# A change to a kernel

A Trainium2 kernel in raw Bass for eight cores. Each change is traced through the code before it is run; then its result is given, and at the end why.

## The inputs

From the reference program:

~~~python
D_MODEL = 1024
BATCH = 8
SEQ = 2048
DEPTH = 2
DEC_BATCH = 1
DEC_SEQ = 16384
CHUNK = 128
D_A = D_MODEL // 2
A_HEAD_DIM = 128
A_HEADS = D_A // A_HEAD_DIM
D_B = D_MODEL // 2
B_GROUP_DIM = 128
B_GROUPS = D_B // B_GROUP_DIM
D_PROJ_AB = 2 * D_A + D_B
D_MIX_AB = D_A + D_B
D_C = D_MODEL
CONV_W = 3
D_FF = ((8 * D_MODEL // 3 + 127) // 128) * 128
N_EVEN = (DEPTH + 1) // 2
N_ODD = DEPTH // 2
EPS = 1e-6
def setup_inputs(seed: int = 0) -> dict:
    key = jax.random.key(seed)
    ks = jax.random.split(key, 20)
    f32 = jnp.float32
    nrm = lambda k, shape, scale: jax.random.normal(k, shape, f32) * scale
    return {
        "x_prompt": jax.random.normal(ks[0], (BATCH, SEQ, D_MODEL), f32),
        "x_sample": jax.random.normal(ks[1], (DEC_BATCH, DEC_SEQ, D_MODEL), f32),
        "norm_mix": 1.0 + nrm(ks[2], (DEPTH, D_MODEL), 0.02),
        "w_in_ab": nrm(ks[3], (N_EVEN, D_MODEL, D_PROJ_AB), D_MODEL ** -0.5),
        "sgu_gain": 1.0 + nrm(ks[4], (N_EVEN, A_HEADS, A_HEAD_DIM), 0.02),
        "w_s": nrm(ks[5], (N_EVEN, A_HEADS, CHUNK, CHUNK), CHUNK ** -0.5),
        "b_s": 1.0 + nrm(ks[6], (N_EVEN, A_HEADS, CHUNK), 0.02),
        "w_out_ab": nrm(ks[7], (N_EVEN, D_MIX_AB, D_MODEL), D_MIX_AB ** -0.5),
        "w_in_c": nrm(ks[8], (N_ODD, D_MODEL, 3 * D_C), D_MODEL ** -0.5),
        "conv_w_c": nrm(ks[9], (N_ODD, CONV_W, D_C), CONV_W ** -0.5),
        "conv_b_c": nrm(ks[10], (N_ODD, D_C), 0.02),
        "w_out_c": nrm(ks[11], (N_ODD, D_C, D_MODEL), D_C ** -0.5),
        "norm_ffn": 1.0 + nrm(ks[12], (DEPTH, D_MODEL), 0.02),
        "w_up": nrm(ks[13], (DEPTH, D_MODEL, 2 * D_FF), D_MODEL ** -0.5),
        "ffn_conv_w": nrm(ks[14], (DEPTH, CONV_W, 2 * D_FF), CONV_W ** -0.5),
        "ffn_conv_b": nrm(ks[15], (DEPTH, 2 * D_FF), 0.02),
        "w_down": nrm(ks[16], (DEPTH, D_FF, D_MODEL), D_FF ** -0.5),
        "final_norm": 1.0 + nrm(ks[17], (D_MODEL,), 0.02),
    }
~~~

## The kernel

This version passes the check below. Parts that the changes do not touch are left out, as marked.

~~~python
import numpy as np
import ml_dtypes
import concourse.bass as bass
import concourse.mybir as mybir
from concourse.bass_utils import run_bass_kernel_spmd
F32 = mybir.dt.float32
BF16 = mybir.dt.bfloat16
AF = mybir.ActivationFunctionType
ALU = mybir.AluOpType
AX = mybir.AxisListType
NPBF = ml_dtypes.bfloat16
D = 1024
# ... lines 13 to 18 left out
TW = 412
# ... lines 20 to 25 left out
HC = 6
EPS = 1e-6
SLABS = ("p", "s")
NST = 3
NBF = 6
# ... lines 31 to 34 left out
for _k in ([("wf", j) for j in range(4)] + [("wv", j) for j in range(4)] + [("wu", j) for j in range(4)]
           + [("wfT", g) for g in range(4)] + [("oab", o) for o in range(8)]
           + [("oc", o) for o in range(8)] + [("cin", j, x) for j in range(8) for x in range(3)]
           + [("up", l, i, x) for l in range(2) for i in range(NFC) for x in range(2)]
           + [("dn", l, g, o) for l in range(2) for g in range(3) for o in range(8)]
           + [("dl", l, h) for l in range(2) for h in range(4)] + [("edg", x) for x in range(2)]):
# ... lines 41 to 51 left out
def build_program():
# ... lines 53 to 76 left out
    WST = [nc.alloc_sbuf_tensor("WST%d" % i, [128, 1024], F32) for i in range(NST)]
    WBF = [nc.alloc_sbuf_tensor("WBF%d" % i, [128, 1024], BF16) for i in range(NBF)]
    SCR = nc.alloc_sbuf_tensor("SCR", [128, 17408 + 12 * TW], BF16)
# ... lines 80 to 99 left out
    BIG = BR[:, :].rearrange("p (c n) -> p c n", c=8)
# ... lines 101 to 105 left out
    SQ = SCR[:, 17408:17408 + 8 * TW].rearrange("p (c n) -> p c n", c=8)
    RS2 = [f32_of(SCR, 17408 + (8 + 2 * i) * TW, TW) for i in range(2)]
    CG, CV, SG = [[f32_of(SCR, 2 * CW * (3 * x + i), CW) for i in range(3)] for x in range(3)]
    HT = [f32_of(SCR, 18 * CW + 2 * TW * i, TW) for i in range(8 - HC)]
    XA = [f32_of(SCR, 9216 + 2048 * i, 1024) for i in range(2)]
    XH = [SCR[:, 13312 + 1024 * i:14336 + 1024 * i] for i in range(2)]
    ZB = [SCR[:, 15360 + 1024 * i:16384 + 1024 * i] for i in range(2)]
    WVU = SCR[:, 0:8192].rearrange("p (w c n) -> p w c n", w=2, c=8)
    TAB = SCR[:, 8192:16384].rearrange("p (t b k) -> p t b k", t=4, b=4)
    PB = [SCR[:, 8192 + 4096 * i:12288 + 4096 * i].rearrange("p (c r k) -> p c r k", c=8, r=2) for i in range(2)]
    T1 = f32_of(SCR, 16384, 512)
    PP = [SCR[:, 17408 + 2048 * i:19456 + 2048 * i] for i in range(2)]
    LOOP = {"p": (BR, 4 * W), "s": (SCR, 8192)}
# ... lines 119 to 121 left out
    YR = [SCR[:, 2048 * i:2048 * i + 2048].rearrange("p (b k) -> p b k", b=4) for i in range(4)]
# ... lines 123 to 131 left out
    wplan, wat = [], {}
    def plan(key, unit, ncols):
        n = sum(1 for w in wplan if w[3] is not None)
        wat[key] = len(wplan)
        wplan.append((key, UNITS[unit], ncols, None if key[0] in ("wv", "wu", "edg") else n))
# ... lines 137 to 140 left out
    def plan_ffn(s, l):
        for g in range(4):
            for n, i in enumerate(GROUPS[g]):
                for x in range(2):
                    plan(("up", s, l, i, x), ("up", l, i, x), 1024)
                if g and n == 1:
                    for o in range(8):
                        plan(("dn", s, l, g - 1, o), ("dn", l, g - 1, o), 768)
        for h in range(4):
            plan(("dl", s, l, h), ("dl", l, h), 1024)
    FRONT_UNITS = {"p": ("wv", "wu", "wf"), "s": ("wfT", "wv", "wu")}
    for s in SLABS:
# ... lines 153 to 155 left out
        if s == "s":
            for x in range(2):
                plan(("edg", s, x), ("edg", x), 1024)
        plan_lin("oab", s)
        plan_ffn(s, 0)
        for j in range(8):
            for x in range(3):
                plan(("cin", s, j, x), ("cin", j, x), 1024)
        plan_lin("oc", s)
        plan_ffn(s, 1)
    NW = len(wplan)
    by_slot = {w[3]: w[0] for w in wplan if w[3] is not None}
    def wslot(key):
        return WBF[wplan[wat[key]][3] % NBF]
# ... lines 170 to 174 left out
    def first_ups(l):
        f = [("up", l, 0, t) for t in range(3)]
        more = [("up", l, 1, t) for t in range(3)]
        for t in (3, 4):
            more += [("up", l, 0, t), ("up", l, 1, t)]
        return f, more
    def lin_to_norm(c, n, m):
        out = [("lin", (c, 0), o, t) for o in range(8) for t in range(3)]
        out += [("mask", m, 0), ("sq", n, 0)]
        hq = []
        for o in range(8):
            for t in (3, 4):
                out.append(("lin", (c, 1), o, t))
                out += hq[:2 if o < 7 else 4]
                del hq[:2 if o < 7 else 4]
            if o in (0, 3, 6):
                k = o // 3
                out += [("ns", n, k), ("rs", n, k)]
                if k < 2:
                    out.append(("sq", n, k + 1))
                hq = [("h", n, k, ch) for ch in range(8)]
        return out + hq + [("sq", n, 3), ("mask", m, 1)]
    def down_to_norm(l, n, m):
        out = []
        for t in range(5):
            for o in range(8):
                out.append(("lin", ("dl", l), o, t))
# ... lines 202 to 209 left out
            if t < 4:
                out.append(("sq", n, t))
        return out
    def ffn_steps(l, first_done):
        out = []
        for g in range(4):
            for k, i in enumerate(GROUPS[g]):
                out += [("up", l, i, t) for t in range(5) if not (first_done and i < 2)]
                if g and k == 1:
                    out += [("lin", ("dn", l, g - 1), o, t) for o in range(8) for t in range(5)]
        return out
    def with_sq4(x, n):
        k = x.index(("rs", n, 3))
        return x[:k + 1] + [("sq", n, 4)] + x[k + 1:]
# ... lines 224 to 230 left out
        for n, st in enumerate(base):
# ... lines 232 to 235 left out
    def uv_tile(s, T):
        nq = UVT[s][T][1]
        out = [("vv", T, 0)]
        before = T > 0
# ... lines 240 to 243 left out
        if before:
            out.append(("sp", T - 1, pq - 1))
            out += [("gt", T - 1, o) for o in range(4)]
# ... lines 247 to 257 left out
    def uv_end(s):
        T = len(UVT[s]) - 1
        nq = UVT[s][T][1]
        return [("sp", T, nq - 2), ("sp", T, nq - 1)] + [("gt", T, o) for o in range(4)]
    def front_p():
        out = [("sq", 4, 0)] + root(0) + [("sq", 4, 1)] + hs(0) + root(1) + [("sq", 4, 2)] + hs(1)
        out += root(2) + [("sq", 4, 3)] + spread(uv_tile("p", 0), hs(2))
        out += root(3) + [("sq", 4, 4)] + spread(uv_tile("p", 1), hs(3))
# ... lines 266 to 278 left out
    def front_s():
        out = [("wp", g, k) for g in range(4) for k in range(4)]
        for G in range(8):
            for p in range(8):
                j = 8 * G + p
                out.append(("zb", j))
# ... lines 285 to 290 left out
        out += [("sq", 4, 5), ("zp", 7)] + root(5) + [("sq", 4, 0)] + hs(5) + root(0) + [("sq", 4, 1)] + hs(0)
        out += root(1) + [("sq", 4, 2)] + root(2) + [("sq", 4, 3)] + spread(uv_tile("s", 0), hs(1) + hs(2))
        out += root(3) + [("sq", 4, 4)] + spread(uv_tile("s", 1), hs(3))
        out += root(4) + spread(uv_tile("s", 2), hs(4)) + uv_tile("s", 3) + uv_tile("s", 4) + uv_end("s")
        return out + [("hz",)]
    def after_front():
# ... lines 297 to 300 left out
        out += with_sq4(norm_tail([("mc", 0, t) for t in range(3)], [("mc", 0, 3), ("mc", 0, 4)], 0), 0)
        out += [("mc", j, t) for j in range(1, 8) for t in range(5)]
# ... lines 303 to 306 left out
        for t in (3, 4):
            out += [("ns", 3, t), ("rs", 3, t)]
            if t == 3:
                out.append(("sq", 3, 4))
            out += [("h", 3, t, c) for c in range(8)]
        return out
    A_SHARE = {"up": 0.9, "dn": 0.7, "mc": 2.9}
    def with_first_stage(steps):
        def room(st):
            if st[0] == "up" and st[2] >= 2:
                return A_SHARE["up"]
            if st[0] == "lin" and st[1][0] == "dn":
                return A_SHARE["dn"]
            if st[0] == "mc" and st[1] >= 1:
                return A_SHARE["mc"]
# ... lines 322 to 324 left out
        for st in steps:
            out.append(st)
            have += room(st)
            while u < 128 and have >= (u + 0.5) * per:
# ... lines 329 to 337 left out
    every_lin = every("lin")
    every_up = every("up")
    every_mc = every("mc")
    every_ns = every("ns")
    every_vv = every("vv")
    every_gt = every("gt")
# ... lines 344 to 350 left out
    S_pool0 = Sig(nc, "pool_memsets", range(6))
# ... lines 352 to 355 left out
    S_win = [Sig(nc, "weights_in%d" % m, range(m, NW, NST), 16) for m in range(NST)]
    S_wbf = Sig(nc, "weights_cast", [k for k in range(NW) if wplan[k][0][0] != "edg"])
# ... lines 358 to 367 left out
    S_gb = Sig(nc, "gate_bias", every("gt"))
    S_gt = Sig(nc, "gate_done", every("gt"))
# ... lines 370 to 410 left out
    S_hd = Sig(nc, "h_low_chunks", every_ns)
    S_hp = Sig(nc, "h_high_chunks", [k for k in every_ns if k[2] < 5])
    S_hg = Sig(nc, "h_high_gain", [k for k in every("h") if k[3] >= HC and k[2] < 5])
# ... lines 414 to 439 left out
    def last_user(key):
        if key[0] == "wf":
            return S_fm[3, 3]
        if key[0] == "wfT":
            return S_wpm[key[2], 3]
        if key[0] == "up":
            return (S_ug, S_uv)[key[4]][(*key[1:4], 4)]
        if key[0] == "cin":
            return S_qm[(*key[1:3], 4)]
        if key[0] == "dn":
            return S_lm[key[1], key[0:1] + key[2:4], key[4], 4]
        if key[0] == "dl":
            return S_lm[key[1], ("dl", key[2]), 2 * key[3] + 1, 4]
        return S_lm[key[1], (key[0], key[2]), key[3], 2 if key[2] == 0 else 4]
    def lin_weight(s, c, o):
        if c[0] == "dn":
            g = GROUPS[c[2]]
            return ("dn", s, c[1], c[2], o), [(i % 8, slice(k * 128, (k + 1) * 128)) for k, i in enumerate(g)]
        if c[0] == "dl":
            b = 128 * (o % 2)
            return ("dl", s, c[1], o // 2), [(i % 8, slice(k * 256 + b, k * 256 + b + 128)) for k, i in enumerate(GROUPS[3])]
        return (c[0], s, c[1], o), [(k, slice(k * 128, (k + 1) * 128)) for k in range(8)]
    lin_bank = {k: n % 6 for n, k in enumerate(every_lin)}
    def x_ready(s, n, t):
# ... lines 464 to 470 left out
        c = [("oab", 0 if t < 3 else 1), ("dl", 0), ("oc", 0 if t < 3 else 1), ("dl", 1)][m]
# ... lines 472 to 478 left out
    def sp_program(e):
        nxt = {"k": 0}
        def weights_to(k):
            while nxt["k"] <= min(k, NW - 1):
                kk = nxt["k"]
                m = kk % NST
                if kk >= NST:
                    if wplan[kk - NST][0][0] == "edg":
                        e.wait_ge(*S_hd["s", 4, 5])
                    else:
                        e.wait_ge(*S_wbf[kk - NST])
                n = wplan[kk][2]
                e.dma_start(out=WST[m][:, 0:n], in_=wpack[wplan[kk][1], :, 0:n]).then_inc(S_win[m].s, 16)
                nxt["k"] += 1
        def x_tile(s, t):
            t0, tn = TT[t]
            if s == "p":
                lo, hi = max(t0, HALO), min(t0 + tn, HALO + 2048)
                e.dma_start(out=X[:, :, lo:hi], in_=xt[s][:, :, lo - HALO:hi - HALO]).then_inc(S_xin[t].s, 16)
            else:
                e.wait_ge(*S_yst[t]["p"])
                e.dma_start(out=X[:, :, t0:t0 + tn], in_=xt[s][:, :, t0:t0 + tn]).then_inc(S_xin[t].s, 16)
        x_tile("p", 0)
        consts = [(gvec[:, :], gvec_d.rearrange("p a b -> p (a b)")), (gain[:, :], gain_d[:, :]),
                  (T1, wsT_d.rearrange("q h p -> q (h p)")), (bias[:, :], bias_d.rearrange("p a b -> p (a b)")),
                  (ccw[:, :], ccw_d.rearrange("p a b -> p (a b)")), (ccb[:, :], ccb_d[:, :]),
                  (fcw[:, :], fcw_d.rearrange("p l a b -> p (l a b)")), (fcb[:, :], fcb_d.rearrange("p l b -> p (l b)")),
                  (CDt[:, :], CD_d.rearrange("p a b -> p (a b)")), (WAt[:, :], WA_d[:, :]),
                  (maskt["p"][:, :], maskd["p"].rearrange("p c m -> p (c m)")),
                  (maskt["s"][:, :], maskd["s"].rearrange("p c m -> p (c m)"))]
        for dst, src in consts:
            e.dma_start(out=dst, in_=src).then_inc(S_const.s, 16)
        x_tile("p", 1)
        weights_to(2)
        x_tile("p", 2)
        weights_to(wat["wv", "p", 3] + 1)
        x_tile("p", 3)
        weights_to(wat["wu", "p", 3])
        x_tile("p", 4)
        e.dma_start(out=SCR[:, 8192:16384], in_=TAB_d[:, :]).then_inc(S_tab.s, 16)
        weights_to(wat["dl", "p", 1, 3])
        e.wait_ge(*S_uv["p", 1, NFC - 1, 4])
        e.dma_start(out=MB, in_=MB_d[:, :]).then_inc(S_mb.s, 16)
        weights_to(wat["wfT", "s", 3])
        e.wait_ge(*S_lm["p", ("dl", 1), 7, 4])
        e.wait_ge(S_zst[0].s, S_zst[0].end)
        e.wait_ge(S_zst[1].s, S_zst[1].end)
        for j in range(NPAIR):
            if j >= 8:
                e.wait_ge(*S_zbm[j - 4])
            elif j >= 4:
                e.wait_ge(*S_zhm[j - 4])
            e.dma_start(out=ZR[j % 4], in_=Zd[j:j + 65:64, 0:128, :].rearrange("r s c -> s r c")).then_inc(S_z[j % 4].s, 16)
            if j == 6:
                weights_to(wat["wu", "s", 3])
            if j in (16, 24, 32, 40, 48):
                x_tile("s", (j - 16) // 8)
        weights_to(wat["dl", "s", 1, 3])
# ... lines 537 to 542 stand in the diff
            if key is None:
                return
            m, nout = up_no[key], CT[key[3]][2]
            e.wait_ge(*S_cgc[key])
            e.activation(out=SG[m % 3][:, 0:nout], in_=CG[m % 3][:, 0:nout], func=AF.Silu).then_inc(S_sg.s, 1)
            late["silu"] = None
        def square(s, n, t):
            tn = norm_cols(t)
            i = ns_no[s, n, t]
            if i:
                e.wait_ge(*S_nmm[every_ns[i - 1]])
            if t == 5:
                for x in range(2):
                    kk = wat["edg", s, x]
                    e.wait_ge(*S_win[kk % NST][kk])
                    ins = e.activation(out=SQ[:, :, 125 * x:125 * x + 125], in_=edge(x), func=AF.Square)
                ins.then_inc(S_nsq.s, 1)
                return
            e.wait_ge(*x_ready(s, n, t))
            if (s, n, t) == ("p", 4, 0):
                e.wait_ge(*S_pool0[5])
            t0 = TT[t][0]
            e.activation(out=SQ[:, :, 0:tn], in_=X[:, :, t0:t0 + tn], func=AF.Square).then_inc(S_nsq.s, 1)
        def inverse_root(s, n, t):
            tn = norm_cols(t)
            i = ns_no[s, n, t]
            R = RS2[i % 2][:, 0:tn]
            e.wait_ge(*S_nmm[s, n, t])
            if i >= 2:
                e.wait_ge(*S_hd[every_ns[i - 2]])
                if every_ns[i - 2][2] < 5:
                    e.wait_ge(*S_hp[every_ns[i - 2]])
            e.activation(out=R, in_=bank(6, tn), func=AF.Ln, bias=epsT[:, 0:1], scale=float(1.0 / D)).then_inc(S_nln.s, 1)
            e.wait_ge(*S_nln[s, n, t])
            e.activation(out=R, in_=R, func=AF.Exp, scale=-0.5).then_inc(S_nrs.s, 1)
        def up(s, l, i, t):
            key = (s, l, i, t)
            m = up_no[key]
            b, nout = 2 * (m % 3), CT[t][2]
            fw = fcw[:, l * 132:(l + 1) * 132].rearrange("p (a b) -> p a b", a=3)
            fb = fcb[:, l * 44:(l + 1) * 44]
            e.wait_ge(*S_ug[key])
            if m >= 3:
                e.wait_ge(*S_sg[every_up[m - 3]])
            e.activation(out=CG[m % 3][:, 0:nout], in_=PS[:, b * 512 + 1:b * 512 + 1 + nout], func=AF.Identity,
                         bias=fb[:, i:i + 1], scale=fw[:, 1, i:i + 1]).then_inc(S_cga.s, 1)
            silu()
            j = NFC + i
            e.wait_ge(*S_uv[key])
            if m >= 3:
                e.wait_ge(*S_gm[every_up[m - 3]])
            e.activation(out=CV[m % 3][:, 0:nout], in_=PS[:, b * 512 + 513:b * 512 + 513 + nout], func=AF.Identity,
                         bias=fb[:, j:j + 1], scale=fw[:, 1, j:j + 1]).then_inc(S_cva.s, 1)
            late["silu"] = key
        def mixer_c(s, j, t):
# ... lines 598 to 603 left out
            e.copy(out=CV[sl][:, 0:hn], in_=bank(b, hn)).then_inc(S_qt.s, 1)
# ... lines 605 to 609 left out
        def v_chunk(s, T, i):
            m = vv_no[s, T, i]
            e.wait_ge(*S_vm[s, T, i])
            if m >= 2:
                e.wait_ge(*S_vn[every_vv[m - 2]])
            e.activation(out=VV[s][m % 2], in_=bank(1 + m % 2), func=AF.Gelu_apprx_tanh).then_inc(S_vg.s, 1)
            e.wait_ge(*S_vg[s, T, i])
            if m >= 3:
                e.wait_ge(*S_sp[every_vv[m - 3]])
            e.activation(out=VN[s][m % 3], in_=VV[s][m % 2], func=AF.Square, scale=float(128 ** -0.5)).then_inc(S_vsq.s, 1)
        def u_chunk(s, T, o):
            n = 128 * UVT[s][T][1]
            e.wait_ge(*S_um[s, T, o])
            if T:
                e.wait_ge(*S_gt[s, T - 1, o])
            e.activation(out=UU[s][o][:, 0:n], in_=bank(0, n), func=AF.Gelu_apprx_tanh).then_inc(S_ug0.s, 1)
        def copy_f(nb, q):
            if q >= 2:
                e.wait_ge(*S_fm[nb, q])
                if nb:
                    e.wait_ge(*S_rx[nb - 1, 2 * q - 3])
                else:
                    e.wait_ge(*S_gt["p", 3, q - 2])
                e.copy(out=FC[q - 2], in_=bank(4 * (nb % 2) + q)).then_inc(S_fc.s, 1)
        def radix(nb):
            e.wait_ge(*S_rx[nb, 3])
            e.activation(out=YN[:, nb, :], in_=YR[3][:, nb, :], func=AF.Copy, scale=-1.0).then_inc(S_yn.s, 1)
        def d4(g, b):
            if b % 2 == 0:
                e.wait_ge(*S_dm[g, b])
                if g >= 2:
                    e.wait_ge(*S_cm[g - 2, 3])
                e.copy(out=PP[g % 2][:, 512 * b:512 * b + 512], in_=bank(b)).then_inc(S_dea.s, 1)
        def c4(g, b):
            if b == 0:
                e.wait_ge(*S_cm[g, b])
                e.copy(out=BIG[:, 4 + g, 3:1024:4], in_=PS[:, 2048:2304])
                e.copy(out=BIG[:, 4 + g, 2047:1026:-4], in_=PS[:, 2304:2560]).then_inc(S_cea.s, 1)
            if b == 2:
                e.wait_ge(*S_cm[g, b])
                e.copy(out=BIG[:, 4 + g, 4:2049:4], in_=bank(6)).then_inc(S_cea.s, 1)
        def fold(g, k):
            if k % 2 == 0:
                e.wait_ge(*S_wpm[g, k])
                for x in range(2):
                    c = 2 * k + x
                    ins = e.activation(out=WP[:, c, :, g * 128:(g + 1) * 128], in_=fold_out(g, k, x), func=AF.Copy,
                                       scale=gvec[:, 32 + c:33 + c])
                ins.then_inc(S_wpa.s, 1)
        def stage_b(j):
# ... lines 660 to 665 stand in the diff
        def halo_b(j):
            if j == 3:
                e.wait_ge(*S_zhm[3])
                e.copy(out=phb[:, :], in_=bank(3, 128)).then_inc(S_zhe.s, 1)
        def halo_p():
            e.wait_ge(*S_hpm[0])
            v = PS[:, 1792:1824].rearrange("p (g j x) -> p g j x", g=4, j=4)
            e.copy(out=BIG[:, 4:8, 2051:2054], in_=v[:, :, 0:3, 0]).then_inc(S_hpe.s, 1)
            e.copy(out=BIG[:, 4:8, 0:3], in_=v[:, :, 3:0:-1, 1]).then_inc(S_hpe.s, 1)
        def stage_p(G):
            e.wait_ge(*S_zpm[G, 0])
            stage_p_evict(e.copy, G, 0).then_inc(S_zpa.s, 1)
        def a_load(u):
            if u < 2:
                e.wait_ge(*S_dm[3, 3])
            else:
                e.wait_ge(*S_an[u - 2])
            e.dma_start(out=XA[u % 2], in_=xas[u]).then_inc(S_xa[u % 2].s, 16)
        def a_square(u):
            if u == 0:
                a_load(0)
                a_load(1)
            e.wait_ge(*S_xa[u % 2][u])
            if u >= 2:
                e.wait_ge(*S_am[u - 2])
            e.activation(out=XH[u % 2], in_=XA[u % 2], func=AF.Square, scale=float(D ** -0.5),
                         accum_out=stat[:, 16 + u % 4:17 + u % 4]).then_inc(S_as.s, 1)
        def stage_a(u):
            e.wait_ge(*S_am[u])
            if u >= 2:
                e.wait_ge(*S_zst[u % 2][u - 2])
            e.copy(out=ZB[u % 2], in_=PS[:, 3072:4096]).then_inc(S_ae.s, 1)
            if u + 2 < 128:
                a_load(u + 2)
            e.wait_ge(*S_ae[u])
            e.dma_start(out=Zd[:, u, :], in_=ZB[u % 2]).then_inc(S_zst[u % 2].s, 16)
# ... lines 702 to 711 stand in the diff
                    square(s, *st[1:])
                elif st[0] == "rs":
                    inverse_root(s, *st[1:])
                elif st[0] == "vv":
                    v_chunk(s, *st[1:])
                elif st[0] == "uu":
                    u_chunk(s, *st[1:])
                elif st[0] == "ff":
                    copy_f(*st[1:])
                elif st[0] == "rx":
                    radix(*st[1:])
                elif st[0] == "d4":
                    d4(*st[1:])
                elif st[0] == "c4":
                    c4(*st[1:])
                elif st[0] == "wp":
                    fold(*st[1:])
                elif st[0] == "zb":
                    stage_b(*st[1:])
                elif st[0] == "zh":
                    halo_b(*st[1:])
                elif st[0] == "zp":
                    stage_p(*st[1:])
                elif st[0] == "hp":
                    halo_p()
                elif st[0] == "asq":
                    a_square(*st[1:])
                elif st[0] == "sa":
                    stage_a(*st[1:])
    def edge(x):
        kk = wat["edg", "s", x]
        return WST[kk % NST][:, 0:1000].rearrange("p (c n) -> p c n", c=8)
    def fold_out(g, k, x):
        b = (4 * g + k) % 6
        return PS[:, b * 512 + 256 * x:b * 512 + 256 * x + 256].rearrange("p (r k) -> p r k", r=2)
    def stage_b_out(j):
        return bank(j % 3).rearrange("p (c r k) -> p c r k", c=8, r=2)
    def stage_p_evict(copy, G, h):
        b = 4 + 2 * (G % 2) + h
        v = bank(b).rearrange("p (g j x k) -> p g k j x", g=2, j=8, x=2)
        dst = BIG[:, 4 + 2 * h:6 + 2 * h, 3:2051].rearrange("p g (k n) -> p g k n", n=128)
        copy(out=dst[:, :, :, 8 * G:8 * G + 8], in_=v[:, :, :, :, 0])
        if G:
            return copy(out=dst[:, :, :, 128 - 8 * G:120 - 8 * G:-1], in_=v[:, :, :, :, 1])
        copy(out=dst[:, :, :, 127:120:-1], in_=v[:, :, :, 1:8, 1])
        return copy(out=dst[:, :, :, 64], in_=v[:, :, :, 0, 1])
    def dve_program(e):
        def linear(s, c, o, t):
            key = (s, c, o, t)
            t0, tn = TT[t]
# ... lines 762 to 764 left out
        def mask(s, m, side):
            lo = 0 if side == 0 else W - 3
            c = [("oab", side), ("dl", 0), ("oc", side), ("dl", 1)][m]
# ... lines 768 to 770 left out
        def normed(s, n, t, c):
# ... lines 772 to 775 left out
            if t == 5:
# ... lines 777 to 780 left out
                if c == 7:
                    ins.then_inc(S_hd.s, 1)
                return
            if c >= HC:
# ... lines 785 to 787 left out
            if c == HC - 1:
                ins.then_inc(S_hd.s, 1)
        def up(s, l, i, t):
# ... lines 791 to 854 left out
            e.wait_ge(*S_sp[s, T, nq - 1])
            e.wait_ge(*S_ug0[s, T, o])
            k = gt_no[s, T, o]
            if k:
                e.wait_ge(*S_gt[every_gt[k - 1]])
            e.scalar_tensor_tensor(out=T1[:, 0:n].rearrange("p (q k) -> p q k", q=nq),
                                   in0=bank(GB[o], n).rearrange("p (q k) -> p q k", q=nq), scalar=gain[:, o:o + 1],
                                   in1=bias[:, 128 * o:128 * o + 128].rearrange("p (x k) -> p x k", x=1
                                                                               ).to_broadcast([128, nq, 128]),
                                   op0=ALU.mult, op1=ALU.add).then_inc(S_gb.s, 1)
            e.wait_ge(*S_gb[s, T, o])
            e.tensor_tensor(out=BIG[:, o, lo:hi], in0=T1[:, i0:i0 + hi - lo], in1=UU[s][o][:, i0:i0 + hi - lo],
                            op=ALU.mult).then_inc(S_gt.s, 1)
        def radix(nb):
            b = 4 * (nb % 2)
            y0, y2, yb, yd = [y[:, nb, :] for y in YR]
            e.wait_ge(*S_fc[nb, 2])
            if nb:
                e.wait_ge(*S_rx[nb - 1, 5])
            e.tensor_tensor(out=TA, in0=bank(b), in1=FC[0], op=ALU.add).then_inc(S_rx.s, 1)
            e.tensor_tensor(out=yb, in0=bank(b), in1=FC[0], op=ALU.subtract).then_inc(S_rx.s, 1)
            e.wait_ge(*S_fc[nb, 3])
            e.tensor_tensor(out=TC, in0=bank(b + 1), in1=FC[1], op=ALU.add).then_inc(S_rx.s, 1)
            e.tensor_tensor(out=yd, in0=bank(b + 1), in1=FC[1], op=ALU.subtract).then_inc(S_rx.s, 1)
            e.wait_ge(*S_rx[nb, 2])
            e.tensor_tensor(out=y0, in0=TA, in1=TC, op=ALU.add).then_inc(S_rx.s, 1)
            e.tensor_tensor(out=y2, in0=TA, in1=TC, op=ALU.subtract).then_inc(S_rx.s, 1)
        def d4(g, b):
            if b % 2 == 1:
                e.wait_ge(*S_dm[g, b])
                if g >= 2:
                    e.wait_ge(*S_cm[g - 2, 3])
                e.tensor_copy(out=PP[g % 2][:, 512 * b:512 * b + 512], in_=bank(b)).then_inc(S_ded.s, 1)
        def c4(g, b):
            if b == 1:
                e.wait_ge(*S_cm[g, b])
                e.tensor_copy(out=BIG[:, 4 + g, 5:1026:4], in_=PS[:, 2560:2816])
                e.tensor_copy(out=BIG[:, 4 + g, 2049:1028:-4], in_=PS[:, 2816:3072]).then_inc(S_ced.s, 1)
            if b == 3:
                e.wait_ge(*S_cm[g, b])
                e.tensor_copy(out=BIG[:, 4 + g, 2050:5:-4], in_=bank(7)).then_inc(S_ced.s, 1)
        def fold(g, k):
            if k % 2 == 1:
                e.wait_ge(*S_wpm[g, k])
                for x in range(2):
                    c = 2 * k + x
                    ins = e.tensor_scalar(out=WP[:, c, :, g * 128:(g + 1) * 128], in0=fold_out(g, k, x),
                                          scalar1=gvec[:, 32 + c:33 + c], scalar2=None, op0=ALU.mult)
                ins.then_inc(S_wpd.s, 1)
        def stage_b(j):
# ... lines 905 to 910 stand in the diff
        def stage_p(G):
            e.wait_ge(*S_zpm[G, 1])
            stage_p_evict(e.tensor_copy, G, 1).then_inc(S_zpd.s, 1)
        e.wait_ge(S_const.s, S_const.end)
        e.tensor_copy(out=wsT[:, :], in_=T1).then_inc(S_wsT.s, 1)
        e.wait_ge(*S_pool0[5])
        for s in SLABS:
            for st in STEPS[s]:
                if st[0] in ("gt", "sp") and late["v"] is not None:
                    v_scale(*late["v"])
                if st[0] == "up":
                    up(s, *st[1:])
                elif st[0] == "lin":
                    linear(s, *st[1:])
                elif st[0] == "mc":
                    mixer_c(s, *st[1:])
                elif st[0] == "h":
                    normed(s, *st[1:])
                elif st[0] == "mask":
                    mask(s, *st[1:])
                elif st[0] == "vv":
                    v_chunk(s, *st[1:])
                elif st[0] == "gt":
                    gate(s, *st[1:])
                elif st[0] == "rx":
                    radix(*st[1:])
                elif st[0] == "d4":
                    d4(*st[1:])
                elif st[0] == "c4":
                    c4(*st[1:])
                elif st[0] == "wp":
                    fold(*st[1:])
                elif st[0] == "zb":
                    stage_b(*st[1:])
                elif st[0] == "zp":
                    stage_p(*st[1:])
    GB = (3, 4, 5, 7)
    def gain_tile(s, n, c):
        if n < 4:
            return HT[c - HC]
        last = wplan[wat["wf" if s == "p" else "wfT", s, 3]][3]
        return WBF[(last + 1 + c - HC) % NBF][:, 0:2 * TW].bitcast(F32)
    def norm_out(n, t, c):
        t0, tn = TT[t]
        if n == 3:
# ... lines 956 to 992 stand in the diff
            if s == "p":
                e.wait_ge(*S_fm[3, 3])
            e.memset(H[:, :, 0:1], 0.0).then_inc(S_hz.s, 1)
            e.memset(H[:, :, 2055:2056], 0.0).then_inc(S_hz.s, 1)
        def normed(s, n, t, c):
            if c < HC or t == 5:
                return
# ... lines 1000 to 1005 stand in the diff
            e.wait_ge(*S_hg[key])
            e.wait_ge(*S_nrs[s, n, t])
            ins = e.tensor_tensor(out=norm_out(n, t, c), in0=tmp,
                                  in1=RS2[ns_no[s, n, t] % 2][:, 0:tn], op=ALU.mult)
            if c == 7:
                ins.then_inc(S_hp.s, 1)
        def store(s, t):
            t0, tn = TT[t]
            lo, hi = max(t0, HALO), min(t0 + tn, HALO + 2048)
            e.wait_ge(*S_hd[s, 3, t])
            e.wait_ge(*S_hp[s, 3, t])
            e.dma_start(out=yout[s][:, :, lo - HALO:hi - HALO], in_=X[:, :, lo:hi]).then_inc(S_yst[t].s, 16)
        def gated(s, l, i, t):
            key = (s, l, i, t)
            m = up_no[key]
            h0, hn, nout = CT[t]
            if t == 0 and i >= 8:
                e.wait_ge(*S_lm[s, ("dn", l, (i - 8) // 6), 7, 4])
            e.wait_ge(*S_sg[key])
            e.wait_ge(*S_cvc[key])
            e.tensor_tensor(out=BIG[:, i % 8, h0:h0 + nout], in0=SG[m % 3][:, 0:nout], in1=CV[m % 3][:, 0:nout],
                            op=ALU.mult).then_inc(S_gm.s, 1)
        def v_chunk(s, T, i):
            m = vv_no[s, T, i]
            ms, rs = stat[:, 4 * (m % 2):4 * (m % 2) + 4], stat[:, 8 + 4 * (m % 2):12 + 4 * (m % 2)]
            e.wait_ge(*S_vms[s, T, i])
            if m >= 2:
                e.wait_ge(*S_vn[every_vv[m - 2]])
            e.tensor_scalar(out=rs, in0=ms, scalar1=EPS, scalar2=None, op0=ALU.add).then_inc(S_vep.s, 1)
            e.wait_ge(*S_vep[s, T, i])
            e.tensor_tensor(out=rs, in0=rs, in1=halfT[:, 0:4], op=ALU.pow).then_inc(S_vrs.s, 1)
        def a_norm(u):
            ms, rs = stat[:, 16 + u % 4:17 + u % 4], stat[:, 20 + u % 4:21 + u % 4]
            e.wait_ge(*S_as[u])
            e.tensor_scalar(out=rs, in0=ms, scalar1=EPS, scalar2=None, op0=ALU.add).then_inc(S_aep.s, 1)
            e.wait_ge(*S_aep[u])
            e.tensor_tensor(out=rs, in0=rs, in1=halfT[:, 0:1], op=ALU.pow).then_inc(S_ars.s, 1)
            e.wait_ge(*S_ars[u])
            e.tensor_scalar(out=XH[u % 2], in0=XA[u % 2], scalar1=rs, scalar2=None, op0=ALU.mult).then_inc(S_an.s, 1)
        def ff_halo():
            e.wait_ge(*S_dm[3, 3])
            e.memset(BIG[:, 4:8, 0:3], 0.0).then_inc(S_bz.s, 1)
            e.memset(BIG[:, 4:8, 2051:2054], 0.0).then_inc(S_bz.s, 1)
        e.memset(X[:, :, 0:3], 0.0).then_inc(S_pool0.s, 1)
        e.memset(X[:, :, 2051:2054], 0.0).then_inc(S_pool0.s, 1)
        e.memset(onesb[:, :], 1.0).then_inc(S_pool0.s, 1)
        e.memset(epsT[:, :], EPS).then_inc(S_pool0.s, 1)
# ... lines 1053 to 1074 stand in the diff
                    edges(s)
                elif st[0] == "asq":
                    a_norm(*st[1:])
    def pe_program(e):
        bank_free = {b: S_pool0[5] for b in range(8)}
        def linear(s, c, o, t):
            key = (s, c, o, t)
            t0, tn = TT[t]
            b = lin_bank[key]
            wkey, rows = lin_weight(s, c, o)
            e.wait_ge(*S_wbf[wat[wkey]])
            e.wait_ge(*bank_free[b])
            if c[0] in ("dn", "dl") and o == 0 and t == 0:
                e.wait_ge(*S_gm[s, c[1], GROUPS[3 if c[0] == "dl" else c[2]][-1], 4])
            if c == ("oab", 0) and o == 0 and t == 0:
                e.wait_ge(*S_gt[s, len(UVT[s]) - 1, 3])
                if s == "p":
                    e.wait_ge(*S_cea[3, 2])
                    e.wait_ge(*S_ced[3, 3])
                    e.wait_ge(*S_bz[1])
                else:
                    e.wait_ge(*S_zpa[7])
                    e.wait_ge(*S_zpd[7])
                    e.wait_ge(*S_hpe[1])
            if c == ("oc", 0) and o == 0 and t == 0:
                e.wait_ge(*S_qo[s, 7, 4])
            for j, (r, w) in enumerate(rows):
                ins = e.matmul(bank(b, tn), lhsT=wslot(wkey)[:, w], rhs=BIG[:, r, t0:t0 + tn],
                               start=(j == 0), stop=(j == len(rows) - 1))
            ins.then_inc(S_lm.s, 1)
            bank_free[b] = S_le[key]
        def norm_sum(s, n, t):
            tn = norm_cols(t)
            e.wait_ge(*S_nsq[s, n, t])
            e.wait_ge(*bank_free[6])
            for c in range(8):
                ins = e.matmul(bank(6, tn), lhsT=onesb[:, :], rhs=SQ[:, c, 0:tn], start=(c == 0), stop=(c == 7))
            ins.then_inc(S_nmm.s, 1)
            bank_free[6] = S_nln[s, n, t]
        def h_ready(s, n, t):
            e.wait_ge(*S_hd[s, n, t])
            e.wait_ge(*S_hp[s, n, t])
            if t == 0 and n == 1:
                e.wait_ge(*S_hz[s, 1])
        def up(s, l, i, t):
            key = (s, l, i, t)
            h0, hn, nout = CT[t]
            if i == 0:
                h_ready(s, 1 + l, t)
            for x, done in ((0, S_ug), (1, S_uv)):
                b = 2 * (up_no[key] % 3) + x
                wkey = ("up", s, l, i, x)
                e.wait_ge(*S_wbf[wat[wkey]])
# ... lines 1128 to 1133 left out
        def mixer_c(s, j, t):
# ... lines 1135 to 1138 left out
            for x, (lo, n) in enumerate([(h0, hn), (h0, hn), (h0 + 1, nout)]):
                b = 3 * (mc_no[key] % 2) + x
                wkey = ("cin", s, j, x)
                e.wait_ge(*S_wbf[wat[wkey]])
# ... lines 1143 to 1149 left out
        def v_chunk(s, T, i):
# ... lines 1151 to 1153 left out
            if i == 0:
                for t in range(UVN[s][T] + 1):
                    h_ready(s, 4, t)
                if s == "s":
                    e.wait_ge(*S_hd[s, 4, 5])
                e.wait_ge(*S_wbf[wat["wu", s, 3]])
# ... lines 1160 to 1185 left out
        def project_f(nb, q):
# ... lines 1187 to 1189 left out
            for c in range(8):
                key = ("wf", "p", c // 2)
                if nb == 0 and q == 0:
                    e.wait_ge(*S_wbf[wat[key]])
# ... lines 1194 to 1237 left out
        def fold(g, k):
            b = (4 * g + k) % 6
            e.wait_ge(*S_wbf[wat["wfT", "s", g]])
            e.wait_ge(*bank_free[b])
            for x in range(2):
                c = 2 * k + x
                ins = e.matmul(PS[:, b * 512 + 256 * x:b * 512 + 256 * x + 256],
                               lhsT=wslot(("wfT", "s", g))[:, c * 128:(c + 1) * 128], rhs=CDt[:, 0:256], start=True, stop=True)
# ... lines 1246 to 1300 left out
        e.wait_ge(*S_pool0[5])
        for s in SLABS:
            for st in STEPS[s]:
                if st[0] == "up":
                    up(s, *st[1:])
                elif st[0] == "lin":
                    linear(s, *st[1:])
                elif st[0] == "mc":
# ... lines 1309 to 1317 left out
                elif st[0] == "gt":
# ... lines 1319 to 1325 left out
                elif st[0] == "wp":
                    fold(*st[1:])
                elif st[0] == "zb":
# ... lines 1329 to 1364 left out
def _mb(core):
# ... lines 1366 to 1369 left out
    def put(dst, j, x, k):
        a = 2 * np.pi * np.mod(s1 * np.mod(k, S_S), S_S) / S_S
        cos, sin = np.cos(a) / np.sqrt(float(S_S)), np.sin(a) / np.sqrt(float(S_S))
        if j == 0:
            dst[:, x, 0, x], dst[:, x, 1, x] = cos, sin
        else:
            sg = 1.0 if x == 0 else -1.0
            dst[:, 0, 0, x], dst[:, 0, 1, x] = cos, sin
            dst[:, 1, 0, x], dst[:, 1, 1, x] = -sg * sin, sg * cos
# ... lines 1379 to 1390 left out
def _pack(w_in_ab, w_out_ab, w_in_c, w_out_c, w_up, w_down):
# ... lines 1392 to 1395 left out
    for j in range(4):
        rows = w_in_ab[256 * j:256 * j + 256]
        put(("wu", j), rows[:, 0:512])
        put(("wv", j), rows[:, 512:1024])
        put(("wf", j), rows[:, 1024:1536])
        put(("wfT", j), np.ascontiguousarray(w_in_ab[:, 1024 + 128 * j:1152 + 128 * j].T))
    for j in range(8):
        put(("oab", j), w_out_ab[:, 128 * j:128 * j + 128])
        put(("oc", j), w_out_c[:, 128 * j:128 * j + 128])
        for x, lo in enumerate((1024, 2048, 0)):
            put(("cin", j, x), w_in_c[:, lo + 128 * j:lo + 128 * j + 128])
    for l in range(2):
        for i in range(NFC):
            for x in range(2):
                put(("up", l, i, x), w_up[l][:, x * DFF + 128 * i:x * DFF + 128 * i + 128])
        for g in range(3):
            rows = w_down[l][GROUPS[g][0] * 128:(GROUPS[g][-1] + 1) * 128]
            for o in range(8):
                put(("dn", l, g, o), rows[:, 128 * o:128 * o + 128])
        rows = w_down[l][GROUPS[3][0] * 128:(GROUPS[3][-1] + 1) * 128]
        for h in range(4):
            put(("dl", l, h), rows[:, 256 * h:256 * h + 256])
    return out
_CACHE = {}
def kernel(x_prompt, x_sample, norm_mix, w_in_ab, sgu_gain, w_s, b_s, w_out_ab,
           w_in_c, conv_w_c, conv_b_c, w_out_c, norm_ffn, w_up, ffn_conv_w, ffn_conv_b, w_down, final_norm):
    f32 = np.float32
    A = lambda a: np.ascontiguousarray(np.asarray(a, dtype=f32))
# ... lines 1424 to 1429 left out
    wp = _pack(A(w_in_ab)[0], A(w_out_ab)[0], A(w_in_c)[0], A(w_out_c)[0], A(w_up), A(w_down))
# ... lines 1431 to 1446 left out
    for j in range(NCORE):
# ... lines 1448 to 1451 left out
        wj = wp.copy()
        for x, lo in enumerate((0, 2179)):
            wj[UNITS["edg", x], :, 0:1000] = chunks(ext[lo:lo + 125]).reshape(128, 1000)
# ... lines 1455 to 1469 left out
~~~

## The check

Each version is built for the chip and then run in the instruction-level simulator with its race detector on. The run must end, and the outputs must be finite and agree with the reference within bounds. A version can fail by a data race, a semaphore race, a deadlock, NaN or inf, wrong values, a read of memory that it has not written, or a refusal by the build. The simulator fills memory that was never written with NaN and refuses most reads of bytes that still belong to an earlier tile. The race detector takes semaphore waits and drains, with what follows from them, as order. Queue order serves between TensorE's matmuls and transposes, except in the row-tile case below; on another engine it does not order a compute instruction's write after an earlier compute instruction's read, whatever the distance. It also counts as data races, when nothing orders them, two engines on one PSUM bank and 32-partition quadrant, reads included; two matmuls from different row tiles of one tiling mode into one bank and quadrant; and two Pool instructions in which different Q7 cores both read or both write the same 16 partitions, the cores being counted from each operand's start partition. A wait on an engine's compute instruction covers its earlier compute instructions. Most reads of SBUF or PSUM bytes last written under another tensor's name are refused, padding included.

## Change 1, to the kernel above

~~~diff
--- before.py
+++ after.py
@@ -537,6 +537,37 @@
         for t in range(5):
             e.wait_ge(S_yst[t].s, S_yst[t].end)
     def act_program(e):
+        nxt = {"k": 0}
+        def cast_to(k):
+            while nxt["k"] <= min(k, NW - 1):
+                kk = nxt["k"]
+                key, unit, n, slot = wplan[kk]
+                nxt["k"] += 1
+                if key[0] == "edg":
+                    continue
+                e.wait_ge(*S_win[kk % NST][kk])
+                if key[0] in ("wv", "wu"):
+                    w = 0 if key[0] == "wv" else 1
+                    dst = SCR[:, 4096 * w + 1024 * key[2]:4096 * w + 1024 * key[2] + 1024]
+                else:
+                    if slot >= NBF:
+                        e.wait_ge(*last_user(by_slot[slot - NBF]))
+                    dst = WBF[slot % NBF][:, 0:n]
+                e.copy(out=dst, in_=WST[kk % NST][:, 0:n]).then_inc(S_wbf.s, 1)
+        def casts(s, st):
+            if st[0] == "lin":
+                c, o, t = st[1:]
+                if c[0] == "dl":
+                    if o == 0 and t == 0:
+                        cast_to(wat[lin_weight(s, c, o)[0]] + 5)
+                elif t == 0 or (t == 3 and c[0] != "dn" and c[1] == 1):
+                    cast_to(wat[lin_weight(s, c, o)[0]] + 5)
+            elif st[0] == "up" and st[3] == 0:
+                cast_to(wat["up", s, st[1], st[2], 0] + (3 if st[2] < 2 else 5))
+            elif st[0] == "mc" and st[2] == 0:
+                cast_to(wat["cin", s, st[1], 0] + (2 if st[1] == 0 else 5))
+            elif st[0] == "mc" and st[1] == 0 and st[2] == 2:
+                cast_to(wat["cin", s, 0, 0] + 5)
         late = {"silu": None}
         def silu():
             key = late["silu"]
@@ -660,6 +691,9 @@
             if j % 2 == 0:
                 G, p = j // 8, j % 8
                 e.wait_ge(*S_zbm[j])
+                if j < 2:
+                    e.wait_ge(*S_hd["p", 3, 4])
+                    e.wait_ge(*S_hp["p", 3, 4])
                 if G >= 2:
                     e.wait_ge(*S_zpm[G - 2, 1])
                 e.copy(out=PB[G % 2][:, :, :, 32 * p:32 * p + 32], in_=stage_b_out(j)).then_inc(S_zba.s, 1)
@@ -702,10 +736,19 @@
         e.wait_ge(S_const.s, S_const.end)
         for s in SLABS:
             for st in STEPS[s]:
+                if st[0] == "lin":
+                    silu()
+                casts(s, st)
+                if st == ("sq", 4, 2) and s == "p":
+                    cast_to(wat["wu", "p", 3])
+                elif st[0] == "gt" and s == "p" and st[1] == 2:
+                    cast_to(wat["wf", "p", st[2]])
+                elif st[0] == "wp" and st[2] == 0:
+                    cast_to(wat["wfT", "s", st[1]])
+                elif st == ("zb", 12):
+                    cast_to(wat["wu", "s", 3])
                 if st[0] == "up":
                     up(s, *st[1:])
-                elif st[0] == "lin":
-                    silu()
                 elif st[0] == "mc":
                     mixer_c(s, *st[1:])
                 elif st[0] == "sq":
@@ -905,6 +948,9 @@
             if j % 2 == 1:
                 G, p = j // 8, j % 8
                 e.wait_ge(*S_zbm[j])
+                if j < 2:
+                    e.wait_ge(*S_hd["p", 3, 4])
+                    e.wait_ge(*S_hp["p", 3, 4])
                 if G >= 2:
                     e.wait_ge(*S_zpm[G - 2, 1])
                 e.tensor_copy(out=PB[G % 2][:, :, :, 32 * p:32 * p + 32], in_=stage_b_out(j)).then_inc(S_zbd.s, 1)
@@ -956,37 +1002,6 @@
             return X[:, c, t0:t0 + tn]
         return H0[:, c, E0 + t0:E0 + t0 + tn] if n == 4 else H[:, c, 1 + t0:1 + t0 + tn]
     def pool_program(e):
-        nxt = {"k": 0}
-        def cast_to(k):
-            while nxt["k"] <= min(k, NW - 1):
-                kk = nxt["k"]
-                key, unit, n, slot = wplan[kk]
-                nxt["k"] += 1
-                if key[0] == "edg":
-                    continue
-                e.wait_ge(*S_win[kk % NST][kk])
-                if key[0] in ("wv", "wu"):
-                    w = 0 if key[0] == "wv" else 1
-                    dst = SCR[:, 4096 * w + 1024 * key[2]:4096 * w + 1024 * key[2] + 1024]
-                else:
-                    if slot >= NBF:
-                        e.wait_ge(*last_user(by_slot[slot - NBF]))
-                    dst = WBF[slot % NBF][:, 0:n]
-                e.tensor_copy(out=dst, in_=WST[kk % NST][:, 0:n]).then_inc(S_wbf.s, 1)
-        def casts(s, st):
-            if st[0] == "lin":
-                c, o, t = st[1:]
-                if c[0] == "dl":
-                    if o == 0 and t == 0:
-                        cast_to(wat[lin_weight(s, c, o)[0]] + 5)
-                elif t == 0 or (t == 3 and c[0] != "dn" and c[1] == 1):
-                    cast_to(wat[lin_weight(s, c, o)[0]] + 5)
-            elif st[0] == "up" and st[3] == 0:
-                cast_to(wat["up", s, st[1], st[2], 0] + (3 if st[2] < 2 else 5))
-            elif st[0] == "mc" and st[2] == 0:
-                cast_to(wat["cin", s, st[1], 0] + (2 if st[1] == 0 else 5))
-            elif st[0] == "mc" and st[1] == 0 and st[2] == 2:
-                cast_to(wat["cin", s, 0, 0] + 5)
         def edges(s):
             e.wait_ge(*S_vm[s, len(UVT[s]) - 1, UVT[s][-1][1] - 1])
             e.wait_ge(*S_um[s, len(UVT[s]) - 1, 3])
@@ -1000,6 +1015,8 @@
             t0, tn = TT[t]
             key = (s, n, t, c)
             e.wait_ge(*x_ready(s, n, t))
+            if (s, n, t, c) == ("p", 4, 0, HC):
+                e.wait_ge(*S_pool0[5])
             tmp = gain_tile(s, n, c)[:, 0:tn]
             e.tensor_scalar(out=tmp, in0=X[:, c, t0:t0 + tn], scalar1=gvec[:, n * 8 + c:n * 8 + c + 1],
                             scalar2=None, op0=ALU.mult).then_inc(S_hg.s, 1)
@@ -1053,22 +1070,16 @@
         e.memset(halfT[:, :], -0.5).then_inc(S_pool0.s, 1)
         e.memset(BIG[:, 0:4, :], 0.0).then_inc(S_pool0.s, 1)
         e.wait_ge(S_const.s, S_const.end)
-        cast_to(wat["wu", "p", 3])
         for s in SLABS:
             for st in STEPS[s]:
-                casts(s, st)
                 if st[0] == "up":
                     gated(s, *st[1:])
                 elif st[0] == "h":
                     normed(s, *st[1:])
                     if st[1] == 3 and st[3] == 7:
                         store(s, st[2])
-                        if s == "p" and st[2] == 4:
-                            cast_to(wat["wu", "s", 3])
                 elif st[0] == "vv":
                     v_chunk(s, *st[1:])
-                elif st[0] == "gt" and s == "p" and st[1] == 2:
-                    cast_to(wat["wf", "p", st[2]])
                 elif st[0] == "bz":
                     ff_halo()
                 elif st[0] == "hz":
~~~

### Trace

1. The diff, hunk by hunk.
- `act_program`, top: `cast_to` and `casts` move in from Pool, with `e.copy` in place of `e.tensor_copy`. They read WST, write WBF or SCR 0:8192, wait on S_win and `last_user`, and increment S_wbf.
- ACT `stage_b`: for j < 2, waits on S_hd and S_hp of `("p", 3, 4)` before PB is written.
- ACT main loop: `silu()` on "lin" moves ahead of `casts`. Explicit casts come at `("sq", 4, 2)` in p, at `gt` with T = 2, at `("wp", g, 0)` and at `("zb", 12)`.
- DVE `stage_b`: the same two waits for j < 2.
- Pool: `cast_to` and `casts` leave.
- Pool `normed`: a wait on S_pool0[5] before its first use.
- Pool main loop: the initial cast, the cast after `store(p, 4)`, the `gt` casts and the `casts` call leave.

2. Is the cast legal on ACT? Input is fp32 in SBUF, output bf16 in SBUF, equal widths n. ScalarE does plain copies. S_wbf keeps a single incrementing engine, in plan order, so its counts still follow the list of its Sig. This closes.

3. First casts, slab p. ACT reaches `("sq", 4, 2)` after sq 0, root 0, sq 1 and root 1. These need x tiles 0 and 1, which SP issues before any S_wbf wait. SP then runs `weights_to(2)` and `x_tile("p", 2)`, and `weights_to(wat["wv", "p", 3] + 1)` stops at kk = 3 for S_wbf[0]. ACT casts kk = 0 as soon as S_win allows, so SP moves on; 8 casts run in step with the 3 WST slots. They wait on no PE result, since wv and wu have slot None. PE first needs them in `uv_tile("p", 0)`, later in the steps. This closes.

4. wf at `("gt", 2, o)`: slots 0 to 3 are below NBF, so there is only a wait on S_win. SP loads wf after wu with no wait but earlier S_wbf values. The gain tiles for n = 4 in slab p are slots 4 and 5, later written by the casts of oab 0 and 1. Those now run on ACT, while Pool was the reader. ACT's `v_chunk` waits S_vm, PE raised S_vm after `h_ready(s, 4, t)`, and that waits S_hp, which follows Pool's `c == 7` read. The order is carried through PE, so no race shows.

5. Can ACT block on `last_user` while PE needs ACT? At `("up", i, 0)` with i ≥ 2 the last cast is kk = wat + 5; its slot's former owner is unit wat − 1, the unit before this one in the plan. For i = 2 that is `("up", 1, 1)`, whose last user is S_uv[.., 1, 4]. ACT's own `up(1, 4)` has already waited for it. For dn with t = 0 the former owner of the last cast is the preceding dn unit, whose last user is the lin before this step; PE needs DVE evictions for it, not later ACT work. For dl at o = 0, t = 0 PE waits S_gm of the last up, which needs S_sg; `silu()` now stands before `casts`, so S_sg is raised first. This closes.

6. dl of slab p, l = 1: `cast_to(wat + 5)` covers dl 0 to 3, wfT 0 and wfT 1. SP loads wfT after `e.wait_ge(*S_uv["p", 1, NFC - 1, 4])`, which does not depend on these casts. wfT 3 needs S_wbf of wfT 0, which this step supplies. wfT 2 and 3 are cast at `("wp", 2, 0)` and `("wp", 3, 0)`. This closes.

7. Pool's first `normed`: X's edge memsets are on Pool too, and the added `e.wait_ge(*S_pool0[5])` orders them before the read.

8. PB starts at SCR 8192. Pool's HT tiles lie below 9216 and start at 18·CW, so an overlap is possible. The waits for j < 2 order both ACT and DVE after Pool's last HT read. WVU in slab s (SCR 0:8192) is written at zb 12, after ACT's wait at zb 0; S_hp and S_hd there cover the earlier Pool and DVE reads of CG, CV, SG. No race shows.

9. The wv and wu casts of slab s, at `elif st == ("zb", 12): cast_to(wat["wu", "s", 3])`. Does SP need them earlier? SP's loop issues the Z load for j, and then `if j == 6: weights_to(wat["wu", "s", 3])`. `FRONT_UNITS["s"]` is wfT, wv, wu, so the units run wfT 0–3, wv 0–3, wu 0–3. With NST = 3:
- wv 0 waits S_wbf of wfT 1: cast already.
- wv 1 waits wfT 2, wv 2 waits wfT 3: both cast during the wp steps, which front `front_s`.
- wv 3 waits S_wbf of wv 0: cast only at ACT's zb 12.
So SP stands inside j = 6, with Z loads 0 to 6 issued and none for 7 or above.

10. Can ACT reach zb 12 with those loads? `front_s` emits `out.append(("zb", j))` with j = 8·G + p rising, and each even j runs `e.wait_ge(*S_zbm[j])` on ACT. Trips: j = 0, 2, 4, 6 use loads 0 to 6 and can finish. At j = 8 ACT waits S_zbm[8], raised by PE's stage-b product of pair 8. The PE lines for "zb" are left out, but pair 8 arrives only through `e.dma_start(out=ZR[j % 4], ...)` with j = 8, with its own S_z count; SP's reuse wait `S_zbm[j - 4]` shows that zbm marks the reading of that buffer. PE cannot even pass pair 7 without load 7.

11. Could anything else cast wv 0 sooner? Printed calls before zb 12 in slab s reach only wfT 3: `casts` fires on lin, up and mc, none of which the printed `front_s` lines before zb 12 emit, and step 6's dl call ends at wfT 1. Before the change Pool ran `cast_to(wat["wu", "s", 3])` after `store(p, 4)`, with no `zb` wait ahead of it in its own stream, so SP's stop at j = 6 was released. Now the cycle is: SP at wv 3 → ACT cast at zb 12 → ACT zb 8 → PE pair 8 → SP load 8. It does not depend on timing.

12. Ranking: the cycle of step 11 is certain on every schedule. The other moves, including the gain tile reuse and the SCR overlaps, closed on printed waits, so no race is found before it. The forecast is a stop in the early front of slab s, with SP, ACT and PE waiting on one another.

Verdict before the run: it deadlocks (chance of passing: 3 in 100).

### Result

The version deadlocked.

~~~text
DeadlockException: Deadlock detected!
simulate(): machine quiescent with 5 timeline(s) still parked — deadlock:
  Core 0: PE waits for SP, SP waits for ACT, ACT waits for PE.
  Core 0: PE is stuck at I-28909 (EventSemaphore, just before kernel.py:1274): z_in3 (Sem143) is 16 and must be >= 32. SP I-525 (DMACopy, kernel.py:531) would add 16, but comes 11 instructions after I-514, where SP is stuck; 14 more instructions would add to it.
  Core 0: SP is stuck at I-514 (EventSemaphore, just before kernel.py:491): weights_cast (Sem113) is 216 and must be >= 217. ACT I-5395 (TensorCopy, kernel.py:556) would add 1, but comes 9 instructions after I-5386, where ACT is stuck; 207 more instructions would add to it.
  Core 0: ACT is stuck at I-5386 (EventSemaphore, just before kernel.py:699): stage_b_done (Sem144) is 7 and must be >= 9. PE I-28925 (Matmult, kernel.py:1274) would add 1, but comes 16 instructions after I-28909, where PE is stuck; 56 more instructions would add to it.
  Core 0: DVE is stuck at I-11829 (EventSemaphore, just before kernel.py:956): stage_b_done (Sem144) is 7 and must be >= 8. PE I-28925 (Matmult, kernel.py:1274) would add 1, but comes 16 instructions after I-28909, where PE is stuck; 56 more instructions would add to it.
  Core 0: PL is stuck at I-17051 (EventSemaphore, just before kernel.py:1021): x_in0 (Sem103) is 16 and must be >= 32. SP I-545 (DMACopy, kernel.py:500) would add 16, but comes 31 instructions after I-514, where SP is stuck.
~~~

## Trying a fix

Step 9 found this fault, and step 11 closes its cycle. The message agrees: SP I-514 needs weights_cast 217, the cast of wv 0, while ACT, waiting at zb 8, holds 7 of 9 on stage_b_done. The cast call has to stand before that wait, yet behind zb 0's S_hd and S_hp waits.

~~~diff
--- before.py
+++ after.py
@@ -746,5 +746,5 @@
                 elif st[0] == "wp" and st[2] == 0:
                     cast_to(wat["wfT", "s", st[1]])
-                elif st == ("zb", 12):
+                elif st == ("zb", 8):
                     cast_to(wat["wu", "s", 3])
                 if st[0] == "up":
~~~

ACT already reached zb 8 in the failed run, and SP had issued wv 0 to 2. Casting before stage_b(8) needs only S_win; each cast releases SP's next load up to wu 3, then Z load 7 follows. The destination SCR 0:8192 stays behind ACT's waits at zb 0, as it was at zb 12. The remaining risk is a fault later in slab s that the deadlock hid, in reuse of slots or SCR by left-out lines. Chance of passing: 84 in 100.

The patched version passed the check.

The run confirms that casting at `("zb", 8)` cures the cycle and that no later fault remained in slab s; it was not run on a chip. The move adds no wait, but ACT's pair 8 and 10 evictions now follow the eight casts. Of the eight casts, those of wv 0 to 3 and wu 0 release the five loads from wv 3 to wu 3, which SP issues before Z load 7. The `j < 2` waits were not tested alone.

## Why change 1 failed

The rule comes from the code and the message: an engine executes its stream in order, so a cast placed after a wait that needs the same cast never runs. DVE and Pool are only held behind the cycle.

In the original kernel Pool made these casts after `store` of p tile 4, with no `zb` wait ahead of them in its own stream.

A chip would hang too: the Trainium skill's page on debugging hangs lists unsatisfiable semaphore waits as a cause (not run).

The trace in hindsight. Steps 9 to 11 decided it.

Step 5 is false in one place: "For dn with t = 0 the former owner of the last cast is the preceding dn unit". For o = 0 the plan puts `("up", s, l, i, 1)` of the group's second i just before, so its last user is S_uv at t = 4. This does not affect the outcome.

Step 10 rested on left-out PE lines, now borne out by z_in3. Step 8 could not place HT exactly, since the definition of CW is left out. The patched version ran to the end without a race, which bears out the closings of steps 3 to 8 for the other casts and the SCR overlaps.

To carry over. When weight casts move to an engine that also evicts the pipeline's results, find the point where the loader stalls for a cast, and check that the engine reaches that cast before any wait that needs the loader's later transfers.
